# A change to a kernel

A Trainium2 kernel in Tile. Each change is traced through the code before it is run; then its result is given, and at the end why.

## The inputs

From the reference program:

~~~python
D_MODEL = 1024
BATCH = 1
SEQ = 512
DEPTH = 1
HG_HEADS = 4
HG_DK = 128
HG_DV = 128
HG_WIDTH = HG_HEADS * HG_DV
HG_CHUNK = 16
NSA_HEADS = 8
NSA_KV_HEADS = 2
NSA_HEAD_DIM = 64
NSA_WIDTH = NSA_HEADS * NSA_HEAD_DIM
KV_WIDTH = NSA_KV_HEADS * NSA_HEAD_DIM
CMP_BLOCK = 32
CMP_STRIDE = 16
CMP_HIDDEN = 256
SLC_BLOCK = 64
SLC_TOPK = 16
SLC_Q_BLOCK = 64
WINDOW = 512
Q_BLOCK = 128
ROPE_THETA = 500000.0
ROPE_DIM = NSA_HEAD_DIM // 4
D_FF = 2816
CONV_WIDTH = 3
EPS = 1e-6
MIX_WIDTH = HG_WIDTH + NSA_WIDTH
PROJ_SPLITS = (HG_WIDTH, HG_WIDTH, HG_WIDTH, HG_WIDTH, NSA_WIDTH, KV_WIDTH, KV_WIDTH, KV_WIDTH, KV_WIDTH, KV_WIDTH, KV_WIDTH, 3 * NSA_HEADS)
PROJ_WIDTH = sum(PROJ_SPLITS)
NEG_INF = -1e30
FORCE_SCORE = 1e4
kernel_name = 'hymba_hgrn2_nsa_convffn'
F32 = jnp.float32
_drawn_inputs = setup_inputs
def setup_inputs(seed: int = 0) -> dict:
    key = jax.random.key(seed)
    ks = jax.random.split(key, 24)
    def nrm(k, shape, scale):
        return jax.random.normal(k, shape, F32) * scale
    cmp_in = CMP_BLOCK * NSA_HEAD_DIM
    return {
        'x': nrm(ks[0], (BATCH, SEQ, D_MODEL), 1.0),
        'positions': jax.random.randint(ks[1], (BATCH, 1), 0, 1024, dtype=jnp.int32) + jnp.arange(SEQ, dtype=jnp.int32)[None, :],
        'ln1_gain': 1.0 + nrm(ks[2], (DEPTH, D_MODEL), 0.02),
        'w_in': nrm(ks[3], (DEPTH, D_MODEL, PROJ_WIDTH), D_MODEL ** -0.5),
        'hgrn_lb_param': nrm(ks[4], (DEPTH + 1, HG_WIDTH), 0.1),
        'hgrn_out_gain': 1.0 + nrm(ks[5], (DEPTH, HG_WIDTH), 0.02),
        'cmp_pe_k': nrm(ks[6], (DEPTH, CMP_BLOCK, NSA_HEAD_DIM), 0.1),
        'cmp_pe_v': nrm(ks[7], (DEPTH, CMP_BLOCK, NSA_HEAD_DIM), 0.1),
        'cmp_k_w1': nrm(ks[8], (DEPTH, cmp_in, CMP_HIDDEN), cmp_in ** -0.5),
        'cmp_k_w2': nrm(ks[9], (DEPTH, CMP_HIDDEN, NSA_HEAD_DIM), CMP_HIDDEN ** -0.5),
        'cmp_v_w1': nrm(ks[10], (DEPTH, cmp_in, CMP_HIDDEN), cmp_in ** -0.5),
        'cmp_v_w2': nrm(ks[11], (DEPTH, CMP_HIDDEN, NSA_HEAD_DIM), CMP_HIDDEN ** -0.5),
        'nsa_out_gain': 1.0 + nrm(ks[12], (DEPTH, NSA_WIDTH), 0.02),
        'w_o': nrm(ks[13], (DEPTH, MIX_WIDTH, D_MODEL), MIX_WIDTH ** -0.5),
        'ln2_gain': 1.0 + nrm(ks[14], (DEPTH, D_MODEL), 0.02),
        'ffn_w_gate': nrm(ks[15], (DEPTH, D_MODEL, D_FF), D_MODEL ** -0.5),
        'ffn_w_up': nrm(ks[16], (DEPTH, D_MODEL, D_FF), D_MODEL ** -0.5),
        'ffn_conv_w': nrm(ks[17], (DEPTH, CONV_WIDTH, D_FF), CONV_WIDTH ** -0.5),
        'ffn_conv_b': nrm(ks[18], (DEPTH, D_FF), 0.02),
        'ffn_w_down': nrm(ks[19], (DEPTH, D_FF, D_MODEL), D_FF ** -0.5),
        'final_gain': 1.0 + nrm(ks[20], (D_MODEL,), 0.02),
    }
def setup_inputs(seed=0):
    import zlib
    import numpy as np
    out = dict(_drawn_inputs(seed))
    spreads = {}
    factors = {'hgrn_out_gain': 7.792,
     'cmp_pe_k': 5.924,
     'nsa_out_gain': 4.891,
     'ln2_gain': 4.68,
     'ffn_conv_b': 6.711,
     'final_gain': 2.968}
    for name, (base, spread) in spreads.items():
        noise = np.random.default_rng([zlib.crc32(name.encode()), seed]).standard_normal(out[name].shape)
        drawn = base * np.exp(spread * noise) if base else spread * noise
        out[name] = __import__('jax').numpy.asarray(drawn.astype(out[name].dtype))
    for name, factor in factors.items():
        out[name] = (out[name] * factor).astype(out[name].dtype)
    return out
~~~

## The kernel

This version passes the check below. Parts that the changes do not touch are left out, as marked.

~~~python
from contextlib import ExitStack
import concourse.bass as bass
import concourse.tile as tile
from concourse import mybir
from concourse._compat import with_exitstack
F32 = mybir.dt.float32
F32R = mybir.dt.float32r
BF16 = mybir.dt.bfloat16
I32 = mybir.dt.int32
AF = mybir.ActivationFunctionType
ALU = mybir.AluOpType
AX = mybir.AxisListType
PSUM = bass.MemoryType.PSUM
P = 128
SEQ = 512
DM = 1024
KT = DM // P
NT = SEQ // P
D_FF = 2816
FB = D_FF // P
HD = 64
NB = 4
NCMP = 31
EPS = 1e-6
WSLOT = 1120
OFF_HQ, OFF_HF, OFF_HI, OFF_HG = 0, 512, 1024, 1536
OFF_NQ, OFF_KC, OFF_VC, OFF_KS, OFF_VS, OFF_KW, OFF_VW = 2048, 2560, 2688, 2816, 2944, 3072, 3200
C_ID, C_TRI, C_RST, C_II, C_INV, C_VAL, C_KEEP = 0, 128, 256, 768, 832, 833, 834
C_CAUS, C_CMP, C_END = 834, 962, 1474
@with_exitstack
def kernel_body(ctx: ExitStack, tc: tile.TileContext, ins, consts: bass.AP, out: bass.AP, dbg=None):
# ... lines 32 to 34 left out
    w_in = ins["w_in"][0].rearrange("(k p) c -> p k c", p=P)
# ... lines 36 to 39 left out
    cp = ctx.enter_context(tc.tile_pool(name="cp", bufs=1))
    wp = ctx.enter_context(tc.tile_pool(name="wp", bufs=4))
    sm = ctx.enter_context(tc.tile_pool(name="sm", bufs=4))
    def mm(o, lhsT, rhs, start, stop):
        nc.tensor.matmul(o, lhsT, rhs, start=start, stop=stop, skip_group_check=True)
    cst = cp.tile([P, C_KEEP], F32, name="cst")
    ident = cst[:, C_ID:C_ID + P]
    tri = cst[:, C_TRI:C_TRI + P].bitcast(I32)
    rst = cst[:, C_RST:C_RST + SEQ]
    ii = cst[:, C_II:C_II + HD]
    identb = cp.tile([P, P], BF16, name="identb")
    causb = cp.tile([P, P], BF16, name="causb")
    cmpb = cp.tile([P, NT * P], BF16, name="cmpb")
    mhalf = cp.tile([P, 12], F32, name="mhalf")
    nc.gpsimd.memset(mhalf, -0.5)
    halfpi = cp.tile([P, 1], F32, name="halfpi")
    nc.gpsimd.memset(halfpi, 1.5707963267948966)
    def bcast_row(src, n):
        return bass.AP(tensor=src.tensor, offset=src.offset, ap=[[0, P], [1, n]])
    vecT = cp.tile([P, 2, P], F32, name="vecT")
    def rstd_of(ss, n, width):
        ms = sm.tile([P, 12], F32, name="ms", tag="ms")
        nc.vector.tensor_scalar(ms[:, :width], ss, 1.0 / n, EPS, ALU.mult, ALU.add)
        rs = sm.tile([P, 12], F32, name="rs", tag="rs")
        nc.gpsimd.tensor_tensor(rs[:, :width], ms[:, :width], mhalf[:, :width], ALU.pow)
        return rs[:, :width]
    def stage(src, shape):
        n = shape[0] * shape[1]
        st = wp.tile([P, WSLOT], F32, name="ws", tag="ws", bufs=3)[:, :n]
        nc.sync.dma_start(st.rearrange("p (a b) -> p a b", a=shape[0]), src)
        return st
    def hilo(n):
        hi = wp.tile([P, WSLOT], F32R, name="wh", tag="wh")[:, :n]
        lo = wp.tile([P, WSLOT], F32R, name="wl", tag="wl")[:, :n]
        return hi, lo
    def split(dst_hi, dst_lo, src):
        nc.scalar.activation(dst_hi, src, AF.Copy)
        nc.vector.tensor_tensor(dst_lo, src, dst_hi.bitcast(F32), ALU.subtract)
    def chunk(src, shape):
        n = shape[0] * shape[1]
        st = stage(src, shape)
        hi, lo = hilo(n)
        split(hi, lo, st)
        v = lambda a: a.rearrange("p (a b) -> p a b", a=shape[0])
        return v(hi), v(lo)
    def mm3(o, ah, al, bh, bl, first, last):
        mm(o, ah, bh, first, False)
        mm(o, ah, bl, False, False)
        mm(o, al, bh, False, last)
    def norm_T(ps, tag, work, xt, gain_bc, hT, t):
        junk = work.tile([P, DM], F32, name="junk", tag="junk")
        ss = sm.tile([P, 1], F32, name="ss", tag="ss")
        nc.scalar.activation(junk, xt, AF.Square, accum_out=ss)
        rs = rstd_of(ss, DM, 1)
        nc.vector.scalar_tensor_tensor(junk, xt, rs, gain_bc, ALU.mult, ALU.mult)
        transp_split(ps, tag, junk, hT, t, 0, KT)
    def transp_split(ps, tag, src, hT, t, k0, n):
        for q in range(0, n, 4):
            pt = ps.tile([P, 4, P], F32, name="pt", tag=tag)
            for j in range(4):
                nc.tensor.transpose(pt[:, j, :], src[:, (q + j) * P:(q + j + 1) * P], ident)
            k = k0 + q
            split(hT[0][:, k:k + 4, t * P:(t + 1) * P], hT[1][:, k:k + 4, t * P:(t + 1) * P], pt)
    qp = ctx.enter_context(tc.tile_pool(name="qp", bufs=4))
    hTp = ctx.enter_context(tc.tile_pool(name="hTp", bufs=1))
    def new_hT():
        return (hTp.tile([P, KT, SEQ], F32R, name="hTh", tag="hTh"), hTp.tile([P, KT, SEQ], F32R, name="hTl", tag="hTl"))
    with ExitStack() as fc:
        ps = fc.enter_context(tc.tile_pool(name="ps", bufs=2, space=PSUM))
        fp = fc.enter_context(tc.tile_pool(name="fp", bufs=1))
        def bank(tag, bufs=2):
            return ps.tile([P, SEQ], F32, name="b" + tag, tag=tag, bufs=bufs)
        def unit(name, dt=F32):
            return fp.tile([P, SEQ], dt, name=name, tag="u", bufs=10)
        def hw(name):
            return fp.tile([P, SEQ], F32, name=name, tag="hw", bufs=5)
        xin = fp.tile([P, NT, DM], F32, name="xin", tag="xm")
        gln1 = qp.tile([P, DM], F32, name="gln1", tag="q")
# ... lines 118 to 126 left out
        hh, hl = hT
        vv = fp.tile([P, NT, 2, 2, 2, HD], F32R, name="vv")
        gates = fp.tile([P, NT, 3, 2, NB], F32, name="gates")
        wv = []
        for half in range(2):
            st = wp.tile([P, WSLOT], F32, name="ws", tag="ws", bufs=3)
            sv = st.rearrange("p (k c) -> p k c", k=4)
            nc.sync.dma_start(sv[:, :, 0:P], w_in[:, 4 * half:4 * half + 4, OFF_VS:OFF_VS + P])
            nc.sync.dma_start(sv[:, :, P:280], w_in[:, 4 * half:4 * half + 4, OFF_VW:OFF_VW + 152])
            hi, lo = hilo(WSLOT)
            split(hi, lo, st)
            wv.append((hi.rearrange("p (k c) -> p k c", k=4), lo.rearrange("p (k c) -> p k c", k=4)))
        for t in range(NT):
            o = bank("mm")[:, :280]
            tk = slice(t * P, (t + 1) * P)
            for k in range(KT):
                wh, wl = wv[k // 4]
                mm3(o, hh[:, k, tk], hl[:, k, tk], wh[:, k % 4, :], wl[:, k % 4, :], k == 0, k == KT - 1)
# ... lines 145 to 149 left out
        msk = fp.tile([P, C_END - C_KEEP], F32, name="msk", tag="k", bufs=4)
# ... lines 151 to 154 left out
        pos_i = fp.tile([P, SEQ], I32, name="pos_i", tag="u", bufs=10)
# ... lines 156 to 163 left out
        gnsa = fp.tile([P, 512], F32, name="gnsa")
        nc.sync.dma_start(gnsa, bcast_row(ins["nsa_out_gain"], 512))
        ghg = fp.tile([P, 512], F32, name="ghg")
        nc.sync.dma_start(ghg, bcast_row(ins["hgrn_out_gain"], 512))
        pv = bank("pt")
# ... lines 169 to 171 left out
        lbt = cp.tile([P, 8, 4], F32, name="lbt")
# ... lines 173 to 184 left out
        ctab, stab = unit("ctab"), unit("stab")
        nc.vector.tensor_copy(ang, pos_i)
        nc.vector.tensor_scalar(ang, ang, cst[:, C_INV:C_INV + 1], None, ALU.mult)
        MAGIC = 12582912.0
# ... lines 189 to 195 left out
        nc.scalar.activation(ctab, ang, AF.Sin, bias=halfpi, scale=-1.0)
        def proj_T(wh, wl):
            o = bank("mm")
            for k in range(KT):
                mm3(o, wh[:, k, :], wl[:, k, :], hh[:, k, :], hl[:, k, :], k == 0, k == KT - 1)
            return o
        def rope(p):
            sh, y = unit("sh"), unit("y")
            nc.vector.stream_shuffle(sh, p, list(range(8, 16)) + list(range(0, 8)) + list(range(16, 32)))
            nc.vector.tensor_tensor(y, p, ctab, ALU.mult)
            nc.vector.tensor_tensor(sh, sh, stab, ALU.mult)
            nc.vector.tensor_tensor(y, y, sh, ALU.add)
            return y
        kvx = []
        for which, off in enumerate((OFF_KC, OFF_VC)):
# ... lines 211 to 217 left out
            xx = fp.tile([P, 2, SEQ], F32, name="xx", tag="junk", bufs=2)
# ... lines 219 to 223 left out
            for s in range(2):
                xa = unit("xa")
# ... lines 226 to 231 left out
        qt2 = [[qp.tile([P, 2, SEQ], F32R, name=f"qs{g}{b}", tag="q") for b in range(2)] for g in range(2)]
        qs = [[qt2[g][b // 2][:, b % 2, :] for b in range(NB)] for g in range(2)]
# ... lines 234 to 249 left out
        kh = [fp.tile([P, 2, SEQ], F32R, name=f"kh{g}", tag="k", bufs=4) for g in range(2)]
        kl = [fp.tile([P, 2, SEQ], F32R, name=f"kl{g}", tag="k", bufs=4) for g in range(2)]
        for br, off in enumerate((OFF_KS, OFF_KW)):
# ... lines 253 to 260 left out
        kc = [fp.tile([P, 2, 32], F32R, name=f"kc{j}") for j in range(2)]
        vc = fp.tile([32, 2, 2, HD], F32R, name="vc")
        for a in (kc[0], kc[1], vc):
            nc.gpsimd.memset(a.bitcast(F32), 0.0)
        for which, (w1n, w2n) in enumerate((("cmp_k_w1", "cmp_k_w2"), ("cmp_v_w1", "cmp_v_w2"))):
            w2 = fp.tile([P, 2, 2, HD], F32, name="w2", tag="w2", bufs=2)
# ... lines 267 to 279 left out
            for m in range(2):
                hs = hid[m][:, :2 * NCMP]
                th = sm.tile([P, 2 * NCMP], F32, name="cth", tag="cth")
                ac = sm.tile([P, 2 * NCMP], F32, name="cac", tag="cac")
# ... lines 284 to 286 left out
            if which == 0:
                o = bank("ms", 1)[:, :2 * NCMP]
# ... lines 289 to 293 left out
            else:
                for g in range(2):
                    o = bank("ms", 1)[0:NCMP, :HD]
# ... lines 297 to 300 left out
        mix = fp.tile([P, NT, DM], F32, name="mix", tag="xm")
        def attention(g, i):
            n = P * (i + 1)
            tk = slice(i * P, (i + 1) * P)
            nmx = sm.tile([P, 3, NB], F32, name="nmx", tag="nmx")
            den = sm.tile([P, 3, NB], F32, name="den", tag="den")
            pcm = sm.tile([P, NB, 32], F32, name="pcm", tag="pcm", bufs=2)
            sc_ = bank("ms", 1)[:, :P]
            s3 = sc_.rearrange("p (b n) -> p b n", b=NB)
            mm(sc_, identb, cmpb[:, i * P:(i + 1) * P], True, False)
            for b in range(NB):
                mm(s3[:, b, :], qs[g][b][:, tk], kc[0][:, g, :], False, False)
                mm(s3[:, b, :], qs[g][b][:, tk], kc[1][:, g, :], False, True)
            nc.vector.tensor_reduce(nmx[:, 0, :], s3, AX.X, ALU.max)
            nc.vector.tensor_tensor(pcm, s3, nmx[:, 0, :].unsqueeze(2).broadcast_to([P, NB, 32]), ALU.subtract)
            nc.scalar.activation(pcm, pcm, AF.Exp)
            nc.vector.tensor_reduce(den[:, 0, :], pcm, AX.X, ALU.add)
            probs = []
            for b in range(NB):
                if i < 2:
                    s = bank("s")[:, :2 * n].rearrange("p (r n) -> p r n", r=2)
                    mm(s, qs[g][b][:, tk], kh[g][:, :, 0:n], True, False)
                    mm(s, qs[g][b][:, tk], kl[g][:, :, 0:n], False, False)
                    mm(s[:, :, i * P:n], identb, causb.unsqueeze(1).broadcast_to([P, 2, P]), False, True)
                    nc.vector.tensor_reduce(nmx[:, 1:3, b], s, AX.X, ALU.max, negate=True)
                    sv = [s[:, 0, :], s[:, 1, :]]
                    u = unit("pn")[:, :2 * n].rearrange("p (r n) -> p r n", r=2)
                    pn = [u[:, 0, :], u[:, 1, :]]
                else:
                    sv, pn = [], []
                    for r in range(2):
                        s = bank("s")[:, :n]
                        mm(s, qs[g][b][:, tk], kh[g][:, r, 0:n], True, False)
                        mm(s, qs[g][b][:, tk], kl[g][:, r, 0:n], False, False)
                        mm(s[:, i * P:n], identb, causb, False, True)
                        nc.vector.tensor_reduce(nmx[:, r + 1, b:b + 1], s, AX.X, ALU.max, negate=True)
                        sv.append(s)
                        pn.append(unit("pn")[:, :n])
                for r in range(2):
                    nc.scalar.activation(pn[r], sv[r], AF.Exp, bias=nmx[:, r + 1, b:b + 1], accum_out=den[:, r + 1, b:b + 1])
                probs.append(pn)
            nc.vector.reciprocal(den, den)
            nc.vector.tensor_tensor(den, den, gates[:, i, :, g, :], ALU.mult)
            if i == 0:
                nc.vector.tensor_scalar(den[:, 0, :], den[:, 0, :], cst[:, C_VAL:C_VAL + 1], None, ALU.mult)
            nc.vector.tensor_tensor(pcm, pcm, den[:, 0, :].unsqueeze(2).broadcast_to([P, NB, 32]), ALU.mult)
            for b in range(NB):
                for r in range(2):
                    nc.vector.tensor_scalar(probs[b][r], probs[b][r], den[:, r + 1, b:b + 1], None, ALU.mult)
            o = bank("o", 1)
            blocks = [(r, j) for r in range(2) for j in range(i + 1)]
            pt = bank("pt")[0:32, :]
            for b in range(NB):
                nc.tensor.transpose(pt[:, b * P:(b + 1) * P], pcm[:, b, :], ident)
            ph, pl = (fp.tile([P, SEQ], F32R, name=nm, tag=nm, bufs=2) for nm in ("ph", "pl"))
            split(ph[0:32, :], pl[0:32, :], pt)
            lhs = vc[:, g].rearrange("p a d -> p (a d)")
            mm(o, lhs, ph[0:32, :], True, False)
            mm(o, lhs, pl[0:32, :], False, False)
            for r, j in blocks:
                pt = bank("pt")
                for b in range(NB):
                    nc.tensor.transpose(pt[:, b * P:(b + 1) * P], probs[b][r][:, j * P:(j + 1) * P], ident)
                ph, pl = (fp.tile([P, SEQ], F32R, name=nm, tag=nm, bufs=2) for nm in ("ph", "pl"))
                split(ph, pl, pt)
                lhs = vv[:, j, r, g].rearrange("p a d -> p (a d)")
                mm(o, lhs, ph, False, False)
                mm(o, lhs, pl, False, (r, j) == blocks[-1])
            osb = hw("osb")
            nc.scalar.activation(osb, o, AF.Copy)
            on = bank("ms", 1)[:, :NB * HD]
            for b in range(NB):
                mm(on[:, b * HD:(b + 1) * HD], osb[:, b * P:(b + 1) * P], ii, True, True)
            head_norm(on, NB, HD, gnsa[:, g * 256:(g + 1) * 256], mix[:, i, 512 + g * 256:512 + (g + 1) * 256])
        def head_norm(o, nh, d, gain, dst):
            o3, d3, g3 = ((a.rearrange("p (h d) -> p h d", h=nh) if len(a.shape) == 2 else a) for a in (o, dst, gain))
            sq = fp.tile([P, SEQ], F32, name="sq", tag="hw", bufs=5)[:, :nh * d]
            nc.scalar.activation(sq, o, AF.Square)
            ss = sm.tile([P, NB], F32, name="ss4", tag="ss4")
            nc.vector.tensor_reduce(ss, sq.rearrange("p (h d) -> p h d", h=nh), AX.X, ALU.add)
            rs = rstd_of(ss, d, nh)
            s3 = sq.rearrange("p (h d) -> p h d", h=nh)
            nc.vector.tensor_tensor(s3, o3, rs.unsqueeze(2).broadcast_to([P, nh, d]), ALU.mult)
            nc.vector.tensor_tensor(d3, s3, g3, ALU.mult)
        vh = [fp.tile([P, NT, 256], F32, name=f"vh{j}", tag="junk", bufs=2) for j in range(2)]
        at = fp.tile([P, SEQ], F32, name="at")
        nc.gpsimd.memset(at, 0.0)
        def hgrn_nat(off, c0):
            ws = [chunk(w_in[:, 4 * a:4 * a + 4, off + c0:off + c0 + 256], (4, 256)) for a in range(2)]
            for t in range(NT):
                o = bank("mm")[:, :256]
                tk = slice(t * P, (t + 1) * P)
                for k in range(KT):
                    wh, wl = ws[k // 4]
                    mm3(o, hh[:, k, tk], hl[:, k, tk], wh[:, k % 4, :], wl[:, k % 4, :], k == 0, k == KT - 1)
                if off == OFF_HI:
                    nc.scalar.activation(vh[c0 // 256][:, t, :], o, AF.Copy)
                else:
                    d = mix[:, t, c0:c0 + 256]
                    th = hw("gth")[:, :256]
                    nc.scalar.activation(th, o, AF.Tanh, scale=0.5)
                    nc.vector.scalar_tensor_tensor(th, th, 1.0, o, ALU.add, ALU.mult)
                    nc.vector.scalar_tensor_tensor(d, th, 0.5, ghg[:, c0:c0 + 256], ALU.mult, ALU.mult)
        hq, hq2, hkg = {}, {}, {}
        def hgrn_fq(h):
            wh, wl = chunk(w_in[:, :, OFF_HF + h * P:OFF_HF + (h + 1) * P], (KT, P))
            pf = proj_T(wh, wl)
            th = hw("hth")
            nc.scalar.activation(th, pf, AF.Tanh, scale=0.5)
            kg = fp.tile([P, 2, SEQ], F32, name=f"kg{h}", tag="k", bufs=4)
            nc.vector.tensor_scalar(th, th, fb_[:, h:h + 1], fa_[:, h:h + 1], ALU.mult, ALU.add)
            nc.vector.tensor_scalar(kg[:, 0, :], th, -1.0, 1.0, ALU.mult, ALU.add)
            nc.scalar.activation(th, th, AF.Ln)
            nc.vector.tensor_tensor_scan(kg[:, 1, :], rst, th, 0.0, ALU.mult, ALU.add)
            hkg[h] = kg
            wh, wl = chunk(w_in[:, :, OFF_HQ + h * P:OFF_HQ + (h + 1) * P], (KT, P))
            pq = proj_T(wh, wl)
            if h % 2 == 0:
                hq2[h // 2] = qp.tile([P, 2, SEQ], F32, name=f"hq{h}", tag="q")
            q = hq2[h // 2][:, h % 2, :]
            nc.scalar.activation(q, pq, AF.Copy)
            hq[h] = q
        def hgrn_head(h):
            q, k, G = hq[h], hkg[h][:, 0, :], hkg[h][:, 1, :]
            def rel(name, w, at):
                d = hw(name)
                v = lambda a: a.rearrange("p (n w) -> p n w", w=w)
                nc.vector.tensor_tensor(v(d), v(G), v(G)[:, :, at:at + 1].broadcast_to([P, SEQ // w, w]), ALU.subtract)
                return d
            d0 = rel("d0", 32, 15)
            q0, k0 = unit("q0"), unit("k0")
            nc.scalar.activation(q0, d0, AF.Exp)
            nc.scalar.activation(k0, d0, AF.Exp, scale=-1.0)
            nc.vector.tensor_tensor(q0, q0, q, ALU.mult)
            nc.vector.tensor_tensor(k0, k0, k, ALU.mult)
            pa = bank("s")
            for t in range(NT):
                ts = slice(t * P, (t + 1) * P)
                mm(pa[:, ts], k0[:, ts], q0[:, ts], True, True)
            for w in (64, 32):
                e = rel(f"e{w}", 2 * w, w - 1)
                m = unit(f"m{w}")
                ev, mv, qv, kv = (a.rearrange("p (n s w) -> p n s w", s=2, w=w) for a in (e, m, q, k))
                nc.scalar.activation(mv[:, :, 0, :], ev[:, :, 0, :], AF.Exp, scale=-1.0)
                nc.scalar.activation(mv[:, :, 1, :], ev[:, :, 1, :], AF.Exp)
                nc.vector.tensor_tensor(mv[:, :, 0, :], mv[:, :, 0, :], kv[:, :, 0, :], ALU.mult)
                nc.vector.tensor_tensor(mv[:, :, 1, :], mv[:, :, 1, :], qv[:, :, 1, :], ALU.mult)
                for c in range(0, SEQ, 2 * w):
                    r = c % P
                    mm(pa[r:r + w, c + w:c + 2 * w], m[:, c:c + w], m[:, c + w:c + 2 * w], True, True)
            tv = lambda a: a.rearrange("p (t c) -> p t c", t=NT)
            nc.vector.copy_predicated(tv(at), tri.unsqueeze(1).broadcast_to([P, NT, P]), tv(pa))
            qg, kg = unit("qg"), unit("kg")
            eg = hw("eg")
            dd = rel("dd", P, P - 1)
            nc.scalar.activation(eg, G, AF.Exp)
            nc.vector.tensor_tensor(qg[:, P:], eg[:, P:], q[:, P:], ALU.mult)
            nc.scalar.activation(kg[:, :3 * P], dd[:, :3 * P], AF.Exp, scale=-1.0)
            nc.vector.tensor_tensor(kg[:, :3 * P], kg[:, :3 * P], k[:, :3 * P], ALU.mult)
            far = hw("far")
            nc.vector.tensor_scalar(far[:, 0:P], kg[:, 0:P], eg[:, 2 * P - 1:2 * P], None, ALU.mult)
            nc.vector.tensor_scalar(far[:, P:2 * P], qg[:, 3 * P:], eg[:, 3 * P - 1:3 * P], None, ALU.mult)
            kt = lambda t: kg[:, t * P:(t + 1) * P]
            qt = lambda t: qg[:, t * P:(t + 1) * P]
            pairs = [(0, 2, far[:, 0:P], qt(2)), (0, 3, far[:, 0:P], far[:, P:2 * P]), (1, 2, kt(1), qt(2)), (1, 3, kt(1), far[:, P:2 * P])]
            near = [(0, 1, kt(0), qt(1)), (2, 3, kt(2), qt(3))]
            blk = {}
            for lst in (pairs, near):
                pb = bank("s")
                ab = unit("ab")
                for j, (s, c, a, b) in enumerate(lst):
                    mm(pb[:, j * P:(j + 1) * P], a, b, True, True)
                    blk[s, c] = ab[:, j * P:(j + 1) * P]
                nc.scalar.activation(ab[:, :len(lst) * P], pb[:, :len(lst) * P], AF.Copy)
            for t in range(NT):
                blk[t, t] = at[:, t * P:(t + 1) * P]
            o = bank("o", 1)
            for c in range(NT):
                for s in range(c, -1, -1):
                    mm(o[:, c * P:(c + 1) * P], blk[s, c], vh[h // 2][:, s, (h % 2) * P:(h % 2 + 1) * P], s == c, s == 0)
            gs = mix[:, :, h * P:(h + 1) * P]
            head_norm(o, NT, P, gs, gs)
        hgrn_nat(OFF_HI, 0)
        attention(0, 0)
        hgrn_nat(OFF_HI, 256)
        attention(0, 1)
        hgrn_nat(OFF_HG, 0)
        attention(0, 2)
        hgrn_nat(OFF_HG, 256)
        attention(0, 3)
        for h in range(NB):
            hgrn_fq(h)
            attention(1, h)
# ... lines 494 to 496 left out
        x_sb = [qp.tile([P, DM], F32, name=f"x{t}", tag="q") for t in range(NT)]
# ... lines 498 to 514 left out
    with ExitStack() as fc:
        ps = fc.enter_context(tc.tile_pool(name="ps2", bufs=4, space=PSUM))
        fp = fc.enter_context(tc.tile_pool(name="fp2", bufs=1))
        gln2 = fp.tile([P, DM], F32, name="gln2")
        nc.sync.dma_start(gln2, bcast_row(ins["ln2_gain"], DM))
        gfin = fp.tile([P, DM], F32, name="gfin")
# ... lines 521 to 527 left out
        def ffn_T(w, m):
            wh, wl = chunk(w[:, :, m * P:(m + 1) * P], (KT, P))
            o = ps.tile([P, SEQ], F32, name="gu", tag="gu")
            for k in range(KT):
                mm3(o, wh[:, k, :], wl[:, k, :], h2[0][:, k, :], h2[1][:, k, :], k == 0, k == KT - 1)
            return o
        acts = {}
        def block(m):
            pg = ffn_T(w_gate, m)
            cg = fp.tile([P, SEQ], F32, name="cg", tag="cg", bufs=3)
# ... lines 538 to 543 left out
            ah = fp.tile([P, SEQ], F32R, name="ah", tag="ah", bufs=10)
            al = fp.tile([P, SEQ], F32R, name="al", tag="al", bufs=10)
            split(ah, al, cg)
            acts[m] = (ah, al)
        def down_one(blocks, ws, t, h):
            tk = slice(t * P, (t + 1) * P)
            hs = slice(h * 512, (h + 1) * 512)
            o = ps.tile([P, SEQ], F32, name="dn", tag="dn")
            nb = len(blocks)
            for j, m in enumerate(blocks):
                wh, wl = ws[j // 2]
                ah, al = acts[m]
                mm3(o, ah[:, tk], al[:, tk], wh[:, j % 2, :], wl[:, j % 2, :], j == 0, j == nb - 1)
            nc.vector.tensor_tensor(x_sb[t][:, hs], o, x_sb[t][:, hs], ALU.add)
        def down_w(blocks, h):
            hs = slice(h * 512, (h + 1) * 512)
            return [chunk(w_down[:, blocks[j]:blocks[j] + 2, hs], (2, 512)) for j in range(0, len(blocks), 2)]
        def down(blocks):
            for h in range(2):
                ws = down_w(blocks, h)
                for t in range(NT):
                    down_one(blocks, ws, t, h)
# ... lines 566 to 571 left out
        last = groups[-1]
        ws = [down_w(last, h) for h in range(2)]
        for t in range(NT):
            for h in range(2):
                down_one(last, ws[h], t, h)
            junk = fp.tile([P, DM], F32, name="junk", tag="junk", bufs=2)
            ss = sm.tile([P, 1], F32, name="ss", tag="ss")
# ... lines 579 to 582 left out
class _Work:
    def __init__(self, pool):
        self.pool = pool
    def tile(self, shape, dt, name, tag):
        return self.pool.tile(shape, dt, name=name, tag=tag, bufs=2)
_INS = ['x', 'positions', 'ln1_gain', 'w_in', 'hgrn_lb_param', 'hgrn_out_gain', 'cmp_pe_k', 'cmp_pe_v',
        'cmp_k_w1', 'cmp_k_w2', 'cmp_v_w1', 'cmp_v_w2', 'nsa_out_gain', 'w_o', 'ln2_gain',
        'ffn_w_gate', 'ffn_w_up', 'ffn_conv_w', 'ffn_conv_b', 'ffn_w_down', 'final_gain']
def _constants():
# ... lines 592 to 597 left out
    for i in range(NT):
        ok = (16 * n[None, :] + 31 <= (i * P + r)[:, None]) & (n[None, :] < NCMP)
        c[:, C_CMP + i * P:C_CMP + (i + 1) * P] = np.tile(np.where(ok, 0.0, -1e30), (1, NB))
    c[:, C_TRI:C_TRI + P] = r[None, :] >= r[:, None]
    c[:, C_RST:C_RST + SEQ] = np.arange(SEQ)[None, :] % P != 0
    c[:, C_II:C_II + HD] = np.concatenate([np.eye(HD)] * 2)
    half = 8
# ... lines 605 to 610 left out
def kernel(**inputs):
# ... lines 612 to 618 left out
    for name in _INS:
        a = _np.ascontiguousarray(inputs[name])
        arrays[f"in_{name}_dram"] = a
        ins[name] = nc.dram_tensor(f"in_{name}_dram", a.shape, _mybir.dt.from_np(a.dtype), kind="ExternalInput").ap()
    c = _constants()
    arrays["in_consts_dram"] = c
    consts = nc.dram_tensor("in_consts_dram", c.shape, _mybir.dt.from_np(c.dtype), kind="ExternalInput").ap()
    o = nc.dram_tensor("out_0_dram", (1, SEQ, DM), _mybir.dt.from_np(_np.dtype("float32")), kind="ExternalOutput").ap()
# ... lines 627 to 631 left out
~~~

## The check

Each version is built for the chip and then run in the instruction-level simulator with its race detector on. The run must end, and the outputs must be finite and agree with the reference within bounds. A version can fail by a data race, a semaphore race, a deadlock, NaN or inf, wrong values, a read of memory that it has not written, or a refusal by the build. The simulator fills memory that was never written with NaN and refuses most reads of bytes that still belong to an earlier tile. Tile gives a tile its slot at its first write; tiles of one tag take their slots in the order in which the code first writes them, while other ready work may be reordered; a deadlock over slots is found when the kernel is built.

## Change 1, to the kernel above

~~~diff
--- before.py
+++ after.py
@@ -22,7 +22,8 @@
 NB = 4
 NCMP = 31
 EPS = 1e-6
-WSLOT = 1120
+WSLOT = 1024
+PNB, UB = 8, 6
 OFF_HQ, OFF_HF, OFF_HI, OFF_HG = 0, 512, 1024, 1536
 OFF_NQ, OFF_KC, OFF_VC, OFF_KS, OFF_VS, OFF_KW, OFF_VW = 2048, 2560, 2688, 2816, 2944, 3072, 3200
 C_ID, C_TRI, C_RST, C_II, C_INV, C_VAL, C_KEEP = 0, 128, 256, 768, 832, 833, 834
@@ -95,7 +96,7 @@
         transp_split(ps, tag, junk, hT, t, 0, KT)
     def transp_split(ps, tag, src, hT, t, k0, n):
         for q in range(0, n, 4):
-            pt = ps.tile([P, 4, P], F32, name="pt", tag=tag)
+            pt = ps.tile([P, 4, P], F32, name="pt", tag=tag, bufs=3 if tag == "pt" else 4)
             for j in range(4):
                 nc.tensor.transpose(pt[:, j, :], src[:, (q + j) * P:(q + j + 1) * P], ident)
             k = k0 + q
@@ -107,10 +108,13 @@
     with ExitStack() as fc:
         ps = fc.enter_context(tc.tile_pool(name="ps", bufs=2, space=PSUM))
         fp = fc.enter_context(tc.tile_pool(name="fp", bufs=1))
-        def bank(tag, bufs=2):
+        def bank(tag):
+            bufs = {"pt": 3, "o": 1}.get(tag, 2)
             return ps.tile([P, SEQ], F32, name="b" + tag, tag=tag, bufs=bufs)
+        def pn_unit(name):
+            return fp.tile([P, SEQ], F32, name=name, tag="pn", bufs=PNB)
         def unit(name, dt=F32):
-            return fp.tile([P, SEQ], dt, name=name, tag="u", bufs=10)
+            return fp.tile([P, SEQ], dt, name=name, tag="u", bufs=UB)
         def hw(name):
             return fp.tile([P, SEQ], F32, name=name, tag="hw", bufs=5)
         xin = fp.tile([P, NT, DM], F32, name="xin", tag="xm")
@@ -128,20 +132,21 @@
         vv = fp.tile([P, NT, 2, 2, 2, HD], F32R, name="vv")
         gates = fp.tile([P, NT, 3, 2, NB], F32, name="gates")
         wv = []
-        for half in range(2):
-            st = wp.tile([P, WSLOT], F32, name="ws", tag="ws", bufs=3)
-            sv = st.rearrange("p (k c) -> p k c", k=4)
-            nc.sync.dma_start(sv[:, :, 0:P], w_in[:, 4 * half:4 * half + 4, OFF_VS:OFF_VS + P])
-            nc.sync.dma_start(sv[:, :, P:280], w_in[:, 4 * half:4 * half + 4, OFF_VW:OFF_VW + 152])
-            hi, lo = hilo(WSLOT)
+        for k0, nk in ((0, 3), (3, 3), (6, 2)):
+            st = wp.tile([P, WSLOT], F32, name="ws", tag="ws", bufs=3)[:, :nk * 280]
+            sv = st.rearrange("p (k c) -> p k c", k=nk)
+            nc.sync.dma_start(sv[:, :, 0:P], w_in[:, k0:k0 + nk, OFF_VS:OFF_VS + P])
+            nc.sync.dma_start(sv[:, :, P:280], w_in[:, k0:k0 + nk, OFF_VW:OFF_VW + 152])
+            hi = fp.tile([P, WSLOT], F32R, name="wvh", tag="k", bufs=4)[:, :nk * 280]
+            lo = qp.tile([P, WSLOT], F32R, name="wvl", tag="q")[:, :nk * 280]
             split(hi, lo, st)
-            wv.append((hi.rearrange("p (k c) -> p k c", k=4), lo.rearrange("p (k c) -> p k c", k=4)))
+            for k in range(nk):
+                wv.append((hi[:, k * 280:(k + 1) * 280], lo[:, k * 280:(k + 1) * 280]))
         for t in range(NT):
             o = bank("mm")[:, :280]
             tk = slice(t * P, (t + 1) * P)
             for k in range(KT):
-                wh, wl = wv[k // 4]
-                mm3(o, hh[:, k, tk], hl[:, k, tk], wh[:, k % 4, :], wl[:, k % 4, :], k == 0, k == KT - 1)
+                mm3(o, hh[:, k, tk], hl[:, k, tk], wv[k][0], wv[k][1], k == 0, k == KT - 1)
             ov = o[:, 0:256].rearrange("p (r g d) -> p r g d", r=2, g=2)
             split(vv[:, t, :, :, 1, :], vv[:, t, :, :, 0, :], ov)
             gt = gates[:, t].rearrange("p a b c -> p (a b c)")
@@ -152,7 +157,7 @@
         nc.gpsimd.tensor_copy(identb, ident)
         nc.gpsimd.tensor_copy(causb, msk[:, 0:P])
         nc.gpsimd.tensor_copy(cmpb, msk[:, P:])
-        pos_i = fp.tile([P, SEQ], I32, name="pos_i", tag="u", bufs=10)
+        pos_i = fp.tile([P, SEQ], I32, name="pos_i", tag="u", bufs=UB)
         nc.sync.dma_start(pos_i, bcast_row(ins["positions"], SEQ))
         vec = unit("vec")
         nc.gpsimd.memset(vec[:, :2 * P], 0.0)
@@ -182,7 +187,7 @@
         nc.vector.tensor_scalar(fb_, lb, -0.5, 0.5, ALU.mult, ALU.add)
         nc.vector.tensor_tensor(fa_, lb, fb_, ALU.add)
         ang, red = unit("ang"), unit("red")
-        ctab, stab = unit("ctab"), unit("stab")
+        ctab, stab = pn_unit("ctab"), pn_unit("stab")
         nc.vector.tensor_copy(ang, pos_i)
         nc.vector.tensor_scalar(ang, ang, cst[:, C_INV:C_INV + 1], None, ALU.mult)
         MAGIC = 12582912.0
@@ -222,7 +227,7 @@
             xv = xx.rearrange("p g (n j two) -> p j g n two", n=32, two=2)
             ab = []
             for s in range(2):
-                xa = unit("xa")
+                xa = pn_unit("xa")
                 xav = xa.rearrange("p (j g n) -> p j g n", j=8, g=2)
                 pe = vecT[:, 1, 16 * which + 8 * s:16 * which + 8 * s + 8]
                 for g in range(2):
@@ -285,7 +290,7 @@
                 nc.vector.scalar_tensor_tensor(ac, th, 1.0, hs, ALU.add, ALU.mult)
                 act.append(ac)
             if which == 0:
-                o = bank("ms", 1)[:, :2 * NCMP]
+                o = bank("pt")[:, :2 * NCMP]
                 for m in range(2):
                     mm(o, w2[:, m].rearrange("p a d -> p (a d)"), act[m], m == 0, m == 1)
                 o3 = o.rearrange("p (g n) -> p g n", g=2)
@@ -293,85 +298,94 @@
                 nc.vector.scalar_tensor_tensor(kc[1][:, :, 0:NCMP], o3, 0.5, kc[0][:, :, 0:NCMP].bitcast(F32), ALU.mult, ALU.subtract)
             else:
                 for g in range(2):
-                    o = bank("ms", 1)[0:NCMP, :HD]
+                    o = bank("pt")[0:NCMP, :HD]
                     for m in range(2):
                         mm(o, act[m][:, g * NCMP:(g + 1) * NCMP], w2[:, m, 0, :], m == 0, m == 1)
                     nc.scalar.activation(vc[0:NCMP, g, 1, :], o, AF.Copy, scale=0.5)
                     nc.vector.scalar_tensor_tensor(vc[0:NCMP, g, 0, :], o, 0.5, vc[0:NCMP, g, 1, :].bitcast(F32), ALU.mult, ALU.subtract)
         mix = fp.tile([P, NT, DM], F32, name="mix", tag="xm")
-        def attention(g, i):
+        rden = {}
+        def softmax_parts(g, i, r):
             n = P * (i + 1)
             tk = slice(i * P, (i + 1) * P)
-            nmx = sm.tile([P, 3, NB], F32, name="nmx", tag="nmx")
-            den = sm.tile([P, 3, NB], F32, name="den", tag="den")
-            pcm = sm.tile([P, NB, 32], F32, name="pcm", tag="pcm", bufs=2)
-            sc_ = bank("ms", 1)[:, :P]
-            s3 = sc_.rearrange("p (b n) -> p b n", b=NB)
-            mm(sc_, identb, cmpb[:, i * P:(i + 1) * P], True, False)
+            nmx = sm.tile([P, 2, NB], F32, name="nmx", tag="nmx")
+            den = sm.tile([P, 2, NB], F32, name="den", tag="den")
+            if r == 0:
+                pcm = sm.tile([P, NB, 32], F32, name="pcm", tag="pcm", bufs=2)
+                sc_ = bank("s")[:, :P]
+                s3 = sc_.rearrange("p (b n) -> p b n", b=NB)
+                mm(sc_, identb, cmpb[:, i * P:(i + 1) * P], True, False)
+                for b in range(NB):
+                    mm(s3[:, b, :], qs[g][b][:, tk], kc[0][:, g, :], False, False)
+                    mm(s3[:, b, :], qs[g][b][:, tk], kc[1][:, g, :], False, True)
+                nc.vector.tensor_reduce(nmx[:, 0, :], s3, AX.X, ALU.max)
+                nc.vector.tensor_tensor(pcm, s3, nmx[:, 0, :].unsqueeze(2).broadcast_to([P, NB, 32]), ALU.subtract)
+                nc.scalar.activation(pcm, pcm, AF.Exp)
+                den = den[:, 0, :]
+                nc.vector.tensor_reduce(den, pcm, AX.X, ALU.add)
+                nc.vector.reciprocal(den, den)
+                nc.vector.tensor_tensor(den, den, gates[:, i, 0, g, :], ALU.mult)
+                if i == 0:
+                    nc.vector.tensor_scalar(den, den, cst[:, C_VAL:C_VAL + 1], None, ALU.mult)
+                nc.vector.tensor_tensor(pcm, pcm, den.unsqueeze(2).broadcast_to([P, NB, 32]), ALU.mult)
+                return [[pcm[:, b, :] for b in range(NB)]]
+            two = r == 3
+            nr = 2 if two else 1
+            probs = [[] for _ in range(nr)]
             for b in range(NB):
-                mm(s3[:, b, :], qs[g][b][:, tk], kc[0][:, g, :], False, False)
-                mm(s3[:, b, :], qs[g][b][:, tk], kc[1][:, g, :], False, True)
-            nc.vector.tensor_reduce(nmx[:, 0, :], s3, AX.X, ALU.max)
-            nc.vector.tensor_tensor(pcm, s3, nmx[:, 0, :].unsqueeze(2).broadcast_to([P, NB, 32]), ALU.subtract)
-            nc.scalar.activation(pcm, pcm, AF.Exp)
-            nc.vector.tensor_reduce(den[:, 0, :], pcm, AX.X, ALU.add)
-            probs = []
+                s = bank("s")[:, :nr * n]
+                s3 = s.rearrange("p (r n) -> p r n", r=nr)
+                kk = (lambda a: a[g][:, :, 0:n]) if two else (lambda a: a[g][:, r - 1:r, 0:n])
+                mm(s3, qs[g][b][:, tk], kk(kh), True, False)
+                mm(s3, qs[g][b][:, tk], kk(kl), False, False)
+                mm(s3[:, :, i * P:n], identb, causb.unsqueeze(1).broadcast_to([P, nr, P]), False, True)
+                nc.vector.tensor_reduce(nmx[:, :nr, b], s3, AX.X, ALU.max, negate=True)
+                u = pn_unit("pn")[:, :nr * n].rearrange("p (r n) -> p r n", r=nr)
+                for j in range(nr):
+                    nc.scalar.activation(u[:, j, :], s3[:, j, :], AF.Exp, bias=nmx[:, j, b:b + 1], accum_out=den[:, j, b:b + 1])
+                    probs[j].append(u[:, j, :])
+            r0 = 1 if two else r
+            den = den[:, :nr, :]
+            nc.vector.reciprocal(den, den)
+            nc.vector.tensor_tensor(den, den, gates[:, i, r0:r0 + nr, g, :], ALU.mult)
             for b in range(NB):
-                if i < 2:
-                    s = bank("s")[:, :2 * n].rearrange("p (r n) -> p r n", r=2)
-                    mm(s, qs[g][b][:, tk], kh[g][:, :, 0:n], True, False)
-                    mm(s, qs[g][b][:, tk], kl[g][:, :, 0:n], False, False)
-                    mm(s[:, :, i * P:n], identb, causb.unsqueeze(1).broadcast_to([P, 2, P]), False, True)
-                    nc.vector.tensor_reduce(nmx[:, 1:3, b], s, AX.X, ALU.max, negate=True)
-                    sv = [s[:, 0, :], s[:, 1, :]]
-                    u = unit("pn")[:, :2 * n].rearrange("p (r n) -> p r n", r=2)
-                    pn = [u[:, 0, :], u[:, 1, :]]
-                else:
-                    sv, pn = [], []
-                    for r in range(2):
-                        s = bank("s")[:, :n]
-                        mm(s, qs[g][b][:, tk], kh[g][:, r, 0:n], True, False)
-                        mm(s, qs[g][b][:, tk], kl[g][:, r, 0:n], False, False)
-                        mm(s[:, i * P:n], identb, causb, False, True)
-                        nc.vector.tensor_reduce(nmx[:, r + 1, b:b + 1], s, AX.X, ALU.max, negate=True)
-                        sv.append(s)
-                        pn.append(unit("pn")[:, :n])
-                for r in range(2):
-                    nc.scalar.activation(pn[r], sv[r], AF.Exp, bias=nmx[:, r + 1, b:b + 1], accum_out=den[:, r + 1, b:b + 1])
-                probs.append(pn)
-            nc.vector.reciprocal(den, den)
-            nc.vector.tensor_tensor(den, den, gates[:, i, :, g, :], ALU.mult)
-            if i == 0:
-                nc.vector.tensor_scalar(den[:, 0, :], den[:, 0, :], cst[:, C_VAL:C_VAL + 1], None, ALU.mult)
-            nc.vector.tensor_tensor(pcm, pcm, den[:, 0, :].unsqueeze(2).broadcast_to([P, NB, 32]), ALU.mult)
+                for j in range(nr):
+                    nc.vector.tensor_scalar(probs[j][b], probs[j][b], den[:, j, b:b + 1], None, ALU.mult)
+            return probs
+        pend = []
+        def flush(keep):
+            while len(pend) > keep:
+                pend.pop(0)()
+        def pv(o, lhs, rows, srcs, first, last):
+            pt = bank("pt")[0:rows, :]
             for b in range(NB):
-                for r in range(2):
-                    nc.vector.tensor_scalar(probs[b][r], probs[b][r], den[:, r + 1, b:b + 1], None, ALU.mult)
-            o = bank("o", 1)
-            blocks = [(r, j) for r in range(2) for j in range(i + 1)]
-            pt = bank("pt")[0:32, :]
-            for b in range(NB):
-                nc.tensor.transpose(pt[:, b * P:(b + 1) * P], pcm[:, b, :], ident)
-            ph, pl = (fp.tile([P, SEQ], F32R, name=nm, tag=nm, bufs=2) for nm in ("ph", "pl"))
-            split(ph[0:32, :], pl[0:32, :], pt)
-            lhs = vc[:, g].rearrange("p a d -> p (a d)")
-            mm(o, lhs, ph[0:32, :], True, False)
-            mm(o, lhs, pl[0:32, :], False, False)
-            for r, j in blocks:
-                pt = bank("pt")
+                nc.tensor.transpose(pt[:, b * P:(b + 1) * P], srcs[b], ident)
+            ph, pl = (fp.tile([P, SEQ], F32R, name=nm, tag=nm, bufs=2)[0:rows, :] for nm in ("ph", "pl"))
+            split(ph, pl, pt)
+            flush(0)
+            def go():
+                mm(o, lhs, ph, first, False)
+                mm(o, lhs, pl, False, last)
+            pend.append(go)
+        obank = {}
+        def weighted(g, i, r, probs):
+            if r == 0:
+                obank[g, i] = bank("o")
+                pv(obank[g, i], vc[:, g].rearrange("p a d -> p (a d)"), 32, probs[0], True, False)
+                return
+            for a, pr in enumerate(probs):
+                br = a if r == 3 else r - 1
+                for j in range(i + 1):
+                    lhs = vv[:, j, br, g].rearrange("p a d -> p (a d)")
+                    pv(obank[g, i], lhs, P, [pr[b][:, j * P:(j + 1) * P] for b in range(NB)], False, br == 1 and j == i)
+            if br == 1:
+                flush(0)
+                osb = hw("osb")
+                nc.scalar.activation(osb, obank[g, i], AF.Copy)
+                on = bank("pt")[:, :NB * HD]
                 for b in range(NB):
-                    nc.tensor.transpose(pt[:, b * P:(b + 1) * P], probs[b][r][:, j * P:(j + 1) * P], ident)
-                ph, pl = (fp.tile([P, SEQ], F32R, name=nm, tag=nm, bufs=2) for nm in ("ph", "pl"))
-                split(ph, pl, pt)
-                lhs = vv[:, j, r, g].rearrange("p a d -> p (a d)")
-                mm(o, lhs, ph, False, False)
-                mm(o, lhs, pl, False, (r, j) == blocks[-1])
-            osb = hw("osb")
-            nc.scalar.activation(osb, o, AF.Copy)
-            on = bank("ms", 1)[:, :NB * HD]
-            for b in range(NB):
-                mm(on[:, b * HD:(b + 1) * HD], osb[:, b * P:(b + 1) * P], ii, True, True)
-            head_norm(on, NB, HD, gnsa[:, g * 256:(g + 1) * 256], mix[:, i, 512 + g * 256:512 + (g + 1) * 256])
+                    mm(on[:, b * HD:(b + 1) * HD], osb[:, b * P:(b + 1) * P], ii, True, True)
+                head_norm(on, NB, HD, gnsa[:, g * 256:(g + 1) * 256], mix[:, i, 512 + g * 256:512 + (g + 1) * 256])
         def head_norm(o, nh, d, gain, dst):
             o3, d3, g3 = ((a.rearrange("p (h d) -> p h d", h=nh) if len(a.shape) == 2 else a) for a in (o, dst, gain))
             sq = fp.tile([P, SEQ], F32, name="sq", tag="hw", bufs=5)[:, :nh * d]
@@ -422,12 +436,23 @@
             hq[h] = q
         def hgrn_head(h):
             q, k, G = hq[h], hkg[h][:, 0, :], hkg[h][:, 1, :]
-            def rel(name, w, at):
+            B = SEQ // 32
+            v = lambda a: a.rearrange("p (n w) -> p n w", w=32)
+            def rel(name, at):
                 d = hw(name)
-                v = lambda a: a.rearrange("p (n w) -> p n w", w=w)
-                nc.vector.tensor_tensor(v(d), v(G), v(G)[:, :, at:at + 1].broadcast_to([P, SEQ // w, w]), ALU.subtract)
+                nc.vector.tensor_tensor(v(d), v(G), v(G)[:, :, at:at + 1].broadcast_to([P, B, 32]), ALU.subtract)
                 return d
-            d0 = rel("d0", 32, 15)
+            fac = sm.tile([P, 13, NT], F32, name="fac", tag="fac", bufs=2)
+            eb = sm.tile([P, NT, 4], F32, name="eb", tag="eb", bufs=2)
+            nc.scalar.activation(eb.rearrange("p t j -> p (t j)"), v(G)[:, :, 31], AF.Exp)
+            nc.gpsimd.memset(fac, 1.0)
+            e = lambda j: eb[:, :, j]
+            f = lambda j: fac[:, j, :]
+            gp = lambda o, a, b: nc.gpsimd.tensor_tensor(o, a, b, ALU.mult)
+            for o, a, b in ((1, None, 0), (2, 1, 1), (3, 2, 2), (12, 3, 3), (6, None, 3), (5, 6, 2), (4, 5, 1), (9, None, 2), (10, None, 1)):
+                gp(f(o), e(b), f(0) if a is None else f(a))
+            fv = lambda j, n: fac[:, j:j + n, :].rearrange("p j t -> p t j")
+            d0 = rel("d0", 15)
             q0, k0 = unit("q0"), unit("k0")
             nc.scalar.activation(q0, d0, AF.Exp)
             nc.scalar.activation(k0, d0, AF.Exp, scale=-1.0)
@@ -437,60 +462,69 @@
             for t in range(NT):
                 ts = slice(t * P, (t + 1) * P)
                 mm(pa[:, ts], k0[:, ts], q0[:, ts], True, True)
-            for w in (64, 32):
-                e = rel(f"e{w}", 2 * w, w - 1)
-                m = unit(f"m{w}")
-                ev, mv, qv, kv = (a.rearrange("p (n s w) -> p n s w", s=2, w=w) for a in (e, m, q, k))
-                nc.scalar.activation(mv[:, :, 0, :], ev[:, :, 0, :], AF.Exp, scale=-1.0)
-                nc.scalar.activation(mv[:, :, 1, :], ev[:, :, 1, :], AF.Exp)
-                nc.vector.tensor_tensor(mv[:, :, 0, :], mv[:, :, 0, :], kv[:, :, 0, :], ALU.mult)
-                nc.vector.tensor_tensor(mv[:, :, 1, :], mv[:, :, 1, :], qv[:, :, 1, :], ALU.mult)
-                for c in range(0, SEQ, 2 * w):
-                    r = c % P
-                    mm(pa[r:r + w, c + w:c + 2 * w], m[:, c:c + w], m[:, c + w:c + 2 * w], True, True)
+            dx = rel("dx", 31)
+            qe, kx = unit("qe"), unit("kx")
+            nc.scalar.activation(qe, G, AF.Exp)
+            nc.scalar.activation(kx, dx, AF.Exp, scale=-1.0)
+            nc.vector.tensor_tensor(qe, qe, q, ALU.mult)
+            nc.vector.tensor_tensor(kx, kx, k, ALU.mult)
+            t4 = lambda a: a.rearrange("p (t j w) -> p t j w", t=NT, w=32)
+            m = hw("m")
+            mv = t4(m)
+            bc = lambda a, n: a.unsqueeze(3).broadcast_to([P, NT, n, 32])
+            nc.vector.tensor_tensor(mv[:, :, 0:2, :], t4(kx)[:, :, 0:2, :], bc(fv(10, 2), 2), ALU.mult)
+            nc.vector.tensor_tensor(mv[:, :, 2:4, :], t4(qe)[:, :, 2:4, :], bc(fv(8, 2), 2), ALU.mult)
+            for t in range(NT):
+                c = t * P
+                mm(pa[0:64, c + 64:c + 128], m[:, c:c + 64], m[:, c + 64:c + 128], True, True)
+                for r in (0, 64):
+                    mm(pa[r:r + 32, c + r + 32:c + r + 64], kx[:, c + r:c + r + 32], qe[:, c + r + 32:c + r + 64], True, True)
             tv = lambda a: a.rearrange("p (t c) -> p t c", t=NT)
             nc.vector.copy_predicated(tv(at), tri.unsqueeze(1).broadcast_to([P, NT, P]), tv(pa))
-            qg, kg = unit("qg"), unit("kg")
-            eg = hw("eg")
-            dd = rel("dd", P, P - 1)
-            nc.scalar.activation(eg, G, AF.Exp)
-            nc.vector.tensor_tensor(qg[:, P:], eg[:, P:], q[:, P:], ALU.mult)
-            nc.scalar.activation(kg[:, :3 * P], dd[:, :3 * P], AF.Exp, scale=-1.0)
-            nc.vector.tensor_tensor(kg[:, :3 * P], kg[:, :3 * P], k[:, :3 * P], ALU.mult)
-            far = hw("far")
-            nc.vector.tensor_scalar(far[:, 0:P], kg[:, 0:P], eg[:, 2 * P - 1:2 * P], None, ALU.mult)
-            nc.vector.tensor_scalar(far[:, P:2 * P], qg[:, 3 * P:], eg[:, 3 * P - 1:3 * P], None, ALU.mult)
-            kt = lambda t: kg[:, t * P:(t + 1) * P]
-            qt = lambda t: qg[:, t * P:(t + 1) * P]
-            pairs = [(0, 2, far[:, 0:P], qt(2)), (0, 3, far[:, 0:P], far[:, P:2 * P]), (1, 2, kt(1), qt(2)), (1, 3, kt(1), far[:, P:2 * P])]
-            near = [(0, 1, kt(0), qt(1)), (2, 3, kt(2), qt(3))]
-            blk = {}
-            for lst in (pairs, near):
-                pb = bank("s")
-                ab = unit("ab")
-                for j, (s, c, a, b) in enumerate(lst):
-                    mm(pb[:, j * P:(j + 1) * P], a, b, True, True)
-                    blk[s, c] = ab[:, j * P:(j + 1) * P]
-                nc.scalar.activation(ab[:, :len(lst) * P], pb[:, :len(lst) * P], AF.Copy)
-            for t in range(NT):
-                blk[t, t] = at[:, t * P:(t + 1) * P]
-            o = bank("o", 1)
+            nc.vector.tensor_tensor(t4(kx)[:, 0:3], t4(kx)[:, 0:3], fv(4, 4)[:, 0:3].unsqueeze(3).broadcast_to([P, 3, 4, 32]), ALU.mult)
+            nc.vector.tensor_tensor(t4(qe)[:, 1:4], t4(qe)[:, 1:4], fv(0, 4)[:, 1:4].unsqueeze(3).broadcast_to([P, 3, 4, 32]), ALU.mult)
+            pt = bank("pt")[:, :3 * P]
+            for t in range(3):
+                nc.tensor.transpose(pt[:, t * P:(t + 1) * P], kx[:, t * P:(t + 1) * P], ident)
+            kn = hw("kn")[:, :3 * P]
+            nc.scalar.activation(kn, pt, AF.Copy)
+            pst = bank("pt")[:, :3 * P]
+            V = lambda t: vh[h // 2][:, t, (h % 2) * P:(h % 2 + 1) * P]
+            for t in range(3):
+                mm(pst[:, t * P:(t + 1) * P], kn[:, t * P:(t + 1) * P], V(t), True, True)
+            st = hw("st")[:, :3 * P]
+            nc.vector.tensor_copy(st[:, 0:P], pst[:, 0:P])
+            for t in (1, 2):
+                nc.vector.scalar_tensor_tensor(st[:, t * P:(t + 1) * P], st[:, (t - 1) * P:t * P], fac[:, 12, t:t + 1], pst[:, t * P:(t + 1) * P], ALU.mult, ALU.add)
+            o = bank("o")
             for c in range(NT):
-                for s in range(c, -1, -1):
-                    mm(o[:, c * P:(c + 1) * P], blk[s, c], vh[h // 2][:, s, (h % 2) * P:(h % 2 + 1) * P], s == c, s == 0)
+                oc = o[:, c * P:(c + 1) * P]
+                mm(oc, at[:, c * P:(c + 1) * P], V(c), True, c == 0)
+                if c:
+                    mm(oc, qe[:, c * P:(c + 1) * P], st[:, (c - 1) * P:c * P], False, True)
             gs = mix[:, :, h * P:(h + 1) * P]
             head_norm(o, NT, P, gs, gs)
-        hgrn_nat(OFF_HI, 0)
-        attention(0, 0)
-        hgrn_nat(OFF_HI, 256)
-        attention(0, 1)
-        hgrn_nat(OFF_HG, 0)
-        attention(0, 2)
-        hgrn_nat(OFF_HG, 256)
-        attention(0, 3)
+        units = [(g, i, r) for g in range(2) for i in range(NT) for r in ((0, 3) if i < 2 else (0, 1, 2))]
+        todo = []
+        def attention(g):
+            with tc.high_priority(offset=100000):
+                for u in units:
+                    if u[0] != g:
+                        continue
+                    pr = softmax_parts(*u)
+                    if todo:
+                        weighted(*todo.pop())
+                    todo.append((*u, pr))
+                if g == 1:
+                    weighted(*todo.pop())
+        for c0 in (0, 256):
+            hgrn_nat(OFF_HI, c0)
+        attention(0)
+        for c0 in (0, 256):
+            hgrn_nat(OFF_HG, c0)
+        attention(1)
         for h in range(NB):
             hgrn_fq(h)
-            attention(1, h)
             if h:
                 hgrn_head(h - 1)
         hgrn_head(NB - 1)
@@ -599,7 +633,7 @@
         ok = (16 * n[None, :] + 31 <= (i * P + r)[:, None]) & (n[None, :] < NCMP)
         c[:, C_CMP + i * P:C_CMP + (i + 1) * P] = np.tile(np.where(ok, 0.0, -1e30), (1, NB))
     c[:, C_TRI:C_TRI + P] = r[None, :] >= r[:, None]
-    c[:, C_RST:C_RST + SEQ] = np.arange(SEQ)[None, :] % P != 0
+    c[:, C_RST:C_RST + SEQ] = np.arange(SEQ)[None, :] % 32 != 0
     c[:, C_II:C_II + HD] = np.concatenate([np.eye(HD)] * 2)
     half = 8
     inv = (np.float32(500000.0) ** (-np.arange(half, dtype=np.float32) * np.float32(2.0) / np.float32(16.0))).astype(np.float32)
~~~

### Trace

1. The hunks, in order:
   - `WSLOT` 1120→1024; new `PNB, UB = 8, 6`.
   - `transp_split` gives `pt` 3 buffers, any other tag 4.
   - `bank` takes its counts from a dict: `pt` 3, `o` 1, others 2.
   - `pn_unit` adds tag `pn`; `u` falls to 6.
   - `wv` becomes three pieces in tags `k` and `q`.
   - `ctab`, `stab`, `xa` move to `pn`; the compression outputs move from `ms` to `pt`.
   - Attention is cut into `softmax_parts`, `pv`, `weighted`, with lists `pend` and `todo`, under `tc.high_priority`.
   - `hgrn_head` uses 32-wide decay blocks, a `fac` table and a running state `st`.
   - Call order changes; `C_RST` resets every 32.

2. PSUM banks. Before: `mm` 2, `pt` 2, `s` 2, `o` 1, `ms` 1 = 8. After: `mm` 2, `pt` 3, `s` 2, `o` 1 = 8. Every printed `ms` use moved. In the second scope `gu` 4 and `dn` 4 make 8, and the fallback of 4 in `transp_split` suits them. The calls to `transp_split` are in left-out lines.

3. SBUF bytes per partition, small tiles rounded up to 32.
   - `cp`: 3360+256+256+1024+64+32+1024+128 = 6144. `wp`: 11×4096 = 45056. `qp`: 16384. `hTp`: 32768. Sum 100352.
   - `fp`: xm 16384, vv 8192, gates 384, k 16384, u 12288, pn 16384, hw 10240, gnsa and ghg 4096, junk 8192, kc 512, vc 1024, w2 2048, ph and pl 8192, at 2048 = 106368.
   - `sm`: ms and rs 512, ss and ss4 256, nmx and den 256, cth and cac 2048, pcm 1024, fac 448, eb 128 = 4672.
   - Total 211392. The Trainium skill's SBUF page gives about 208 KiB usable. The slack of about 1,400 has to hold any tile in left-out lines. The printed tiles fit.

4. Staging. `st[:, :nk * 280]` is 840, 840 and 560 wide, each below 1024. Pieces (0,3), (3,3), (6,2) append 3+3+2 = 8 entries, so `wv[k]` covers `KT` = 8. The other printed chunks are 4×256, 8×128 and 2×512, all exactly 1024.

5. Are tags `k` and `q` overfull? `k`: three `wvh` and `msk` make 4; `kh`, `kl` follow once the V projection and the mask copies have read them. `q`: `gln1` and three `wvl` make 4; the four `qt2` tiles come after that loop. In code order each slot's last reader precedes its next writer. Later `kg0..3` replace `kh`/`kl`, now after all of attention(1) in the code.

6. Tag `pn`, 8 slots. `ctab`, `stab` and four `xa` take 6. The first pn tiles take 2 more, and the rest follow the last `rope`. In attention, `softmax_parts(u+1)` writes at most 4 while `todo` holds u's 4. Unit u-1's transposes were emitted by `weighted(*todo.pop())` before that. The peak is 8, with no cycle.

7. Could `pend` starve `ph`/`pl`, with 2 slots each? `pv` number n splits into slot n while `go` n-1 is pending; `flush(0)` then emits n-1. Number n+1 reuses slot n-1, whose readers are already in the code. Its `pt` is read by `split` inside the same call, so three banks suffice.

8. The `o` bank. `r == 0` creates it, and `go` runs with `first` True. For i<2, r=3 gives br 0 then 1, with last at br=1, j=i. For i=2,3, r=1 gives br=0 and r=2 gives br=1, which flushes and copies to `osb`. The next `bank("o")` comes after that copy. At the end of attention(0), (0,3,2) stays in `todo`; attention(1) calls its first softmax and then that `weighted`. The last unit (1,3,2) is popped by `if g == 1`. No unit is lost.

9. Softmax operands. For r=1,2, `a[g][:, r - 1:r, 0:n]` is [P,1,n] and the output `s3` matches. For r=3, i=1, 2×256 = 512 columns fills one bank. Gates `r0:r0 + nr` select 1:3, 1:2 or 2:3. `accum_out` writes every `den[:, j, b]` with j<nr before the reciprocal of `den[:, :nr, :]`. For r=0 the reduction writes the one row used.

10. Name `pv`: the tile `pv = bank("pt")` is rebound by `def pv` far below. Its likely readers are left-out lines right after it, so the rebinding is late enough.

11. Decay table. `memset(fac, 1.0)` fills all 13 rows. Then f1=e0, f2=e0e1, f3=e0e1e2, f12=e0e1e2e3, f6=e3, f5=e2e3, f4=e1e2e3, f9=e2, f10=e1; f0, f7, f8, f11 stay 1. Each product's source was written earlier in the list. Tile orders the GpSimd chain, and `f(j)` lies in the same partitions.

12. Block algebra, with G reset every 32. `kx` = k·exp(G31−G), decay to block end, exponent at most 0. `qe` = q·exp(G). Pairs 0→1 and 2→3 use `kx` by `qe` directly. For 64-wide, blocks 0,1 take (e1,1) and blocks 2,3 take (1,e2): the decay meets at 64. `d0` at 15 still lies inside a block. For the state, `kx` takes (e1e2e3, e2e3, e3, 1) and `qe` takes (1, e0, e0e1, e0e1e2). These match the decays to chunk end and from chunk start.

13. Are in-place writes safe? `m` and the `pa` matmuls read unscaled `kx`, `qe`; the scaling is later in the code, and Tile orders it behind those reads. The broadcast `[P, 3, 4, 32]` has three free dims, within the three 3-D patterns that the Trainium skill's DVE scalar-operands page gives tensor_tensor. One input of each scan step is PSUM (`pst`), the other SBUF, which the PSUM page allows.

14. State: `kn` is kxᵀ, so `mm(pst, kn, V)` gives dk×dv. `st_t = st_{t-1}·f12(t) + pst_t` for t=1,2; chunk c reads st c−1. The order start, accumulate, next start keeps each group closed before a later start clears the bank's bits. That needs PE to keep code order within this one tile, which the earlier s loop also needed; same-tile bank tracking supplies it.

15. `hw`: d0, dx, m, kn, st is 5 of 5, and `sq` reuses d0. `u`: q0, k0, qe, kx is 4 of 6. PE transposes of F32 `kx` into F32 `pt` are legal.

16. Weighing. No certain fault was found. What remains is the slack of about 1,400 bytes, left-out lines using `u`, and the builder's `high_priority`. The riskiest new access is the reuse of `ph`/`pl` behind `pend`; `flush(0)` after each `split` closes it. The forecast is that the version passes.

Verdict before the run: it passes the check (chance of passing: 80 in 100).

### Result

The version passed the check.

## Why change 1 passed

A near version deadlocked:

~~~text
DeadlockException: Deadlock detected!
Tile fac_3123 (needed by I-3126, InstMemset from kernel.py::446) is waiting for a slot of tag 'fac' (without tag= or offset=, a tile's tag is its name) of pool 'sm' (bufs=2); all of that tag's slots are held by fac_2814, fac_2969.
Tile sh_500 (needed by I-502, InstStreamShuffle from kernel.py::207) is waiting for a slot of tag 'u' of pool 'fp' (bufs=6); all of that tag's slots are held by ctab_356, stab_357, xa_411, xa_414, xa_455, xa_458.
Tile bmm_569 (needed by I-570, InstMatmult from kernel.py::45) is waiting for a slot of tag 'mm' of pool 'ps' (bufs=2); all of that tag's slots are held by bmm_475, bmm_520.
[cut]
~~~

From that version to this one:

~~~diff
--- before.py
+++ after.py
@@ -112,4 +112,6 @@
             bufs = {"pt": 3, "o": 1}.get(tag, 2)
             return ps.tile([P, SEQ], F32, name="b" + tag, tag=tag, bufs=bufs)
+        def pn_unit(name):
+            return fp.tile([P, SEQ], F32, name=name, tag="pn", bufs=PNB)
         def unit(name, dt=F32):
             return fp.tile([P, SEQ], dt, name=name, tag="u", bufs=UB)
@@ -186,5 +188,5 @@
         nc.vector.tensor_tensor(fa_, lb, fb_, ALU.add)
         ang, red = unit("ang"), unit("red")
-        ctab, stab = unit("ctab"), unit("stab")
+        ctab, stab = pn_unit("ctab"), pn_unit("stab")
         nc.vector.tensor_copy(ang, pos_i)
         nc.vector.tensor_scalar(ang, ang, cst[:, C_INV:C_INV + 1], None, ALU.mult)
@@ -226,5 +228,5 @@
             ab = []
             for s in range(2):
-                xa = unit("xa")
+                xa = pn_unit("xa")
                 xav = xa.rearrange("p (j g n) -> p j g n", j=8, g=2)
                 pe = vecT[:, 1, 16 * which + 8 * s:16 * which + 8 * s + 8]
@@ -339,5 +341,5 @@
                 mm(s3[:, :, i * P:n], identb, causb.unsqueeze(1).broadcast_to([P, nr, P]), False, True)
                 nc.vector.tensor_reduce(nmx[:, :nr, b], s3, AX.X, ALU.max, negate=True)
-                u = fp.tile([P, SEQ], F32, name="pn", tag="pn", bufs=PNB)[:, :nr * n].rearrange("p (r n) -> p r n", r=nr)
+                u = pn_unit("pn")[:, :nr * n].rearrange("p (r n) -> p r n", r=nr)
                 for j in range(nr):
                     nc.scalar.activation(u[:, j, :], s3[:, j, :], AF.Exp, bias=nmx[:, j, b:b + 1], accum_out=den[:, j, b:b + 1])
~~~

The easiest place to break was tag `u`, cut from 10 slots to `UB` = 6. `ctab` and `stab` are read by every `rope`, so they live until the last one. The four `xa` tiles (two for each of `OFF_KC` and `OFF_VC`) are filled in the `kvx` loop. Their readers are left out, likely the compression code, which follows the query and key projections.

In the near version these six came from `unit`. The message shows it: `sh_500` waits for a slot of tag `u` (bufs=6), all held by `ctab_356`, `stab_357` and four `xa`. `rope` needs `sh` and `y` but must have `ctab` and `stab` alive, so the rope that asks for `sh_500` could not start. `bmm_475` and `bmm_520` then hold both `mm` banks, likely as projections awaiting rope, and `bmm_569` waits. The `fac` wait is likely a consequence too. The earlier kernel was protected by `bufs=10`: six held, four left.

Here `ctab, stab = pn_unit("ctab"), pn_unit("stab")` and `xa = pn_unit("xa")` put the six in `pn`, which has 8 slots. `sh` and `y` then have `u` without these holders. The first attention tiles of `pn` come after the ropes and the compression in the code, so waiting for those slots closes no cycle. The rule, a tile waits until a slot of its tag is released, is Tile's and is shown by the message.

On a chip. No chip run of this version is shown, and a pass in the simulator leaves that open.

The trace in hindsight. The forecast was right. Step 6 decided it: six long-lived tiles in 8 `pn` slots, then a peak of 8 in attention. One remark is false: step 2 says that the calls to `transp_split` are in left-out lines, but `norm_T` prints one, `transp_split(ps, tag, junk, hT, t, 0, KT)`; only the callers that choose its tag are left out. The verdict does not rest on it. The trace was incomplete: step 15 counts `u` only in `hgrn_head` ("4 of 6"), and no step counts it during `rope`, where the near version stopped. The space sum recounts to 211392, leaving about 1,400 of about 208 KiB; the pass settles that the left-out tiles fit, and that `high_priority` and the `pend` order build and run in the simulator. Steps 2, 3 and 10 leaned on left-out lines; step 10 guessed the readers of the earlier `pv`.

To carry over. When a tag's slot count is cut, count the tiles that stay alive across each later user of that tag, here `ctab`, `stab` and four `xa` across `rope`, and check that the user's own tiles still have slots.
